# A change to a kernel

A Trainium2 kernel in raw Bass. Each change is traced through the code before it is run; then its result is given, and at the end why.

## The inputs

From the reference program:

~~~python
D_MODEL = 1024
BATCH = 1
SEQ = 512
DEPTH = 2
GRID_W = 64
CTX_LEN = 256
N_MIXERS = 4
RMS_EPS = 1e-6
D_FF = 4 * D_MODEL
GA_HEAD_DIM = 128
GA_N_HEADS = D_MODEL // GA_HEAD_DIM
GA_N_KV = 2
GA_GROUP = GA_N_HEADS // GA_N_KV
ROPE_THETA = 10000.0
Q_BLOCK = 128
HY_ORDER = 2
HY_SHORT = 3
HY_FILTER_HIDDEN = 64
HY_BANDS = 16
HY_EMB = 1 + 2 * HY_BANDS
HY_DECAY_SHORT = 0.3
HY_DECAY_LONG = 1.5
HY_TARGET = 1e-2
SSM_D_INNER = 2 * D_MODEL
SSM_HEAD_DIM = 64
SSM_N_HEADS = SSM_D_INNER // SSM_HEAD_DIM
SSM_GROUPS = 4
SSM_D_STATE = 128
SSM_CONV = 3
SSM_CHUNK = 128
SSM_GN = SSM_GROUPS * SSM_D_STATE
SSM_IN_DIM = 2 * SSM_D_INNER + 2 * SSM_GN + 2 * SSM_N_HEADS
NA_HEAD_DIM = 64
NA_N_HEADS = D_MODEL // NA_HEAD_DIM
NA_KH = 8
NA_KW = 16
kernel_name = 'hybrid_dit_interleaved_prefix_ctx'
~~~

The reference program's inputs, by name, type and shape:

~~~text
x: float32 [1, 512, 1024]
c: float32 [1, 1024]
ctx: float32 [1, 256, 1024]
c_ctx: float32 [1024]
ada_w: float32 [2, 1024, 6144]
ada_b: float32 [2, 6144]
norm_g: float32 [2, 4, 1024]
mlp_w1: float32 [2, 1024, 4096]
mlp_w2: float32 [2, 4096, 1024]
ga_w_in: float32 [1, 1024, 1536]
ga_q_gain: float32 [1, 128]
ga_k_gain: float32 [1, 128]
ga_w_out: float32 [1, 1024, 1024]
hy_w_in: float32 [1, 1024, 3072]
hy_conv_w: float32 [1, 3, 3072]
hy_conv_b: float32 [1, 3072]
hy_f_w1: float32 [1, 33, 64]
hy_f_b1: float32 [1, 64]
hy_f_w2: float32 [1, 64, 64]
hy_f_b2: float32 [1, 64]
hy_f_w3: float32 [1, 64, 4096]
hy_f_freq: float32 [1, 2, 64]
hy_skip: float32 [1, 2, 1024]
hy_w_out: float32 [1, 1024, 1024]
ssm_w_in: float32 [0, 1024, 5184]
ssm_conv_w: float32 [0, 3, 3072]
ssm_conv_b: float32 [0, 3072]
ssm_dt_bias: float32 [0, 2, 32]
ssm_a_log: float32 [0, 2, 32]
ssm_d: float32 [0, 32]
ssm_norm_g: float32 [0, 2048]
ssm_w_out: float32 [0, 2048, 1024]
na_w_in: float32 [0, 1024, 3072]
na_rpb: float32 [0, 16, 15, 31]
na_w_out: float32 [0, 1024, 1024]
~~~

## The kernel

This version passes the check below. Parts that the changes do not touch are left out, as marked.

~~~python
import math
from contextlib import ExitStack
import concourse.bass as bass
import concourse.mybir as mybir
import numpy as np
F32 = mybir.dt.float32
F32R = mybir.dt.float32r
ALU = mybir.AluOpType
ACT = mybir.ActivationFunctionType
AX = mybir.AxisListType
P = 128
D = 1024
KC = D // P
NT = 512
# ... lines 15 to 21 left out
QT = NT // P
# ... lines 23 to 26 left out
QUARTERS = 4
# ... lines 28 to 30 left out
UNIT_K = [QKV_ORDER.index(NH + g) for g in range(NKV)]
UNIT_V = [QKV_ORDER.index(NH + NKV + g) for g in range(NKV)]
OUT_UNITS = 8
MLP_UNITS = QUARTERS * 16
# ... lines 35 to 38 left out
U_HY = U_MLP0 + MLP_UNITS
# ... lines 40 to 44 left out
ADA_RING = 4
ADA_HEAD = 8
ADA_OUT = 24
ADA_ATT = 8
ADA_QUARTER = 16
ADA_ROWS = 80
C_G, C_AB, C_QG, C_KG = 0, 64, 160, 161
C_CW, C_CB, C_SK, C_F = 162, 234, 258, 274
NCOLS = 280
CE, CO, SE, SO, CEI, SEI = range(6)
# ... lines 55 to 58 left out
def build(nc, xT, ctxT, cT, cols, wpack, ahead, apack, fw1, fw2, fw3, featsT, decay, tables, consts, ropes, fdram, out):
    with ExitStack() as ctx:
        def sb(name, shape, dt=F32, stack=ctx):
            return stack.enter_context(nc.sbuf_tensor(name, shape, dt))
        def sem(name):
            return ctx.enter_context(nc.semaphore(name))
# ... lines 65 to 67 left out
        whi = sb("whi", [P, 4, D], F32R)
        wlo = sb("wlo", [P, 4, D], F32R)
        araw = sb("araw", [P, 2, D])
        x = sb("x", [P, KC, NT])
        hhi = sb("hhi", [P, KC, NT], F32R)
        hlo = sb("hlo", [P, KC, NT], F32R)
        ghi = sb("ghi", [P, KC, NT], F32R)
        glo = sb("glo", [P, KC, NT], F32R)
# ... lines 76 to 78 left out
        S = sb("scratch", [P, 12, NT])
        cst = sb("consts", [P, 2, P])
        col = sb("cols", [P, NCOLS])
# ... lines 82 to 89 left out
        asum = sb("asum", [P, ADA_QUARTER])
        qg = sb("qg", [P, 1])
        rq = sb("rq", [P, NH * QT])
        bmax = sb("bmax", [P, 2])
# ... lines 94 to 100 stand in the diff
        y = S[:, 0:KC, :]
        with ExitStack() as area:
            thi = sb("thi", [P, 6, NT], F32R, area)
# ... lines 104 to 123 left out
        with ExitStack() as area:
# ... lines 125 to 128 left out
            es = sb("es", [P, 4, NT], F32, area)
        with ExitStack() as area:
            sb("below2", [P, 12 * NT], F32, area)
            amore = sb("amore", [P, ADA_RING - 2, D], F32, area)
            crow1 = sb("crow1", [P, D], F32, area)
        AB = ctx.enter_context(nc.psum_tensor("bank01", [P, 2, NT], F32))
        B2 = ctx.enter_context(nc.psum_tensor("bank2", [P, NT], F32))
        B3 = ctx.enter_context(nc.psum_tensor("bank3", [P, NT], F32))
        SC = ctx.enter_context(nc.psum_tensor("bank45", [P, 2, NT], F32))
        SD = ctx.enter_context(nc.psum_tensor("bank67", [P, 2, NT], F32))
# ... lines 139 to 151 left out
        arow_in = [sem(f"arow_in{n}") for n in range(ADA_RING)]
# ... lines 153 to 157 left out
        root_done = sem("root_done")
# ... lines 159 to 164 left out
        xrow_done = sem("xrow_done")
        x_out = sem("x_out")
        first_hi = sem("first_hi")
# ... lines 168 to 173 stand in the diff
        relu_done = sem("relu_done")
        hi_done = sem("hi_done")
        lo_done = sem("lo_done")
        unit_done = sem("unit_done")
        evac_done = sem("evac_done")
# ... lines 179 to 181 left out
        ahead_in = [sem(f"ahead_in{n}") for n in range(ADA_RING)]
# ... lines 183 to 194 left out
        thi_done = sem("thi_done")
# ... lines 196 to 217 left out
        scaled_done = sem("scaled_done")
        x_done = sem("x_done")
        ht_done = sem("ht_done")
        hhi_done = sem("hhi_done")
        h_done = sem("h_done")
# ... lines 223 to 248 left out
        g_full = sem("g_full")
        ghi_done = sem("ghi_done")
        g_done = sem("g_done")
        centre_done = sem("centre_done")
        tap_done = sem("tap_done")
# ... lines 254 to 265 left out
        conv_done = sem("conv_done")
# ... lines 267 to 320 left out
        UNIT_RAW = (es[:, 0, :], tap2[:, 0, :])
        UNIT_TAPS = (es[:, 1, :], tap2[:, 1, :])
        SPEC = (S[:, 10, :], es[:, 2, :], S[:, 11, :], S[:, 8, :])
        XC, XC_, XS, XS_ = (S[:, 8 + n, :] for n in range(4))
        def jobs_of(t):
            return [(n, job) for n, job in enumerate(JOBS) if job[0] == t]
        NQ = NH * QT
# ... lines 328 to 338 stand in the diff
            at = 48 * BOUND[b][4] + BOUND[b][5]
            return mods[:, at:at + KC]
        FCOL = {n: C_F + n for n in range(4)}
        def f(ap):
            return ap.bitcast(F32)
# ... lines 344 to 346 left out
        def filter_weights(q, rows, tile=fs):
            at = 4 * (q % 2) + q // 2
# ... lines 349 to 363 left out
        def gcol(l, n, j):
            return gain[:, l, n, j:j + 1]
        def shift(l, t, j, v=0):
            return mods[:, 96 * v + 48 * l + t + j:96 * v + 48 * l + t + j + 1]
# ... lines 368 to 389 left out
        def _(sp):
# ... lines 391 to 446 left out
            def load_row(r, k, used=None, early=False):
                if used is not None:
                    sp.wait_ge(arow_done, used)
                sp.dma_start(arow_slot(k, early), apack[r]).then_inc(arow_in[k], 16)
            for r in range(ADA_ATT):
                load_row(r, r % ADA_RING, r - ADA_RING + 1 if r >= ADA_RING else None, True)
            for r in range(ADA_ATT, ADA_ATT + ADA_RING):
                if r == ADA_ATT + 2:
                    sp.wait_ge(olo_done, NQ // 2)
                load_row(r, r % ADA_RING, r - ADA_RING + 1)
            for j in range(OUT_UNITS):
                u = U_OUT0 + 5 + j
                load_unit(u, u % 2)
# ... lines 460 to 471 stand in the diff
            load_units(U_HY + 5, UNITS)
            for i in range(X_GROUPS):
                sp.wait_ge(x_done, 3 * X_GROUPS + i + 1)
# ... lines 475 to 480 left out
        def _(pool):
# ... lines 482 to 490 left out
            def x_add(i):
# ... lines 492 to 494 left out
                TTP(XSQ[0], XSQ[0], XSQ[i + 1], ALU.add).then_inc(xadd_done, 1)
# ... lines 496 to 568 left out
        def _(act):
            own = Own(act, own_act)
            A = nc.scalar.activation
            def prep(u, s, r):
                act.wait_ge(raw_in[r], (u - r) * 8 + 16)
                if not isinstance(u, int) or u >= 4:
                    act.wait_ge(unit_done, u - 3)
                A(whi[:, s, :], raw[:, r, :], ACT.Copy).then_inc(hi_done, 1)
# ... lines 577 to 688 left out
            for t in range(QKV_UNITS + 2):
# ... lines 690 to 696 left out
                for n, (_, ps, w, r, key, hi, lo) in jobs_of(t - 1):
                    act.wait_ge(job_ss, n + 1)
                    if key:
                        dst = root_of(n)
                    else:
                        h, w = UNIT_Q.index(t - 1), QT
                        dst = rq[:, h * QT:(h + 1) * QT]
# ... lines 704 to 758 left out
            A(crow1[:, :], crow, ACT.Copy).then_inc(crow_done, 1)
# ... lines 760 to 764 left out
            def out_units(u0, b):
# ... lines 766 to 769 left out
                for j in range(OUT_UNITS):
                    u = u0 + j
                    prep(u + AHEAD, (j + AHEAD) % 4, (j + AHEAD) % 2)
                    act.wait_ge(unit_done, u + 1)
                    y_square(b, j, AB[:, j % 2, :])
                    A(y[:, j, :], AB[:, j % 2, :], ACT.Copy, scale=gcol(b // 2, 1, j)).then_inc(evac_done, 1)
                    if b == 0 and j in (1, 3, 5):
                        third = j // 2
                        act.wait_ge(table2_in, 16 * (third + 1))
                        A(t2hi[:, 2 * third:2 * third + 2, :], S[:, 8:10, :], ACT.Copy).then_inc(thi_done, 1)
            def roots(m):
                act.wait_ge(col_done, m + 1)
                A(nroot[:, :], B2[:, 0:QT], ACT.Sqrt, scale=1.0 / D, bias=epst[:, 0:1]).then_inc(root_done, 1)
            def boundary(b):
# ... lines 784 to 796 stand in the diff
                        x_square(i)
                    for j in range(2 * i, 2 * i + 2):
# ... lines 799 to 838 stand in the diff
                    if first and j == 0:
                        act.wait_ge(unit_done, u0 + FIRST)
                    A(ghi[:, j, :], S[:, 10 + j % 2, :], ACT.Copy).then_inc(ghi_done, 1)
# ... lines 842 to 844 left out
                for j in range(8):
# ... lines 846 to 848 left out
                    if last:
                        act.wait_ge(evac_done, u + 1)
                        y_square(2 * l + 1, j, y[:, j, :])
                        act.wait_ge(ysq_done, KC * (2 * l + 1) + j + 1)
                        A(y[:, j, :], y[:, j, :], ACT.Copy, scale=gcol(l, 3, j)).then_inc(yg_done, 1)
            out_units(U_OUT0, 0)
            boundary(0)
            quarter(0, 0, first=True)
            with act.Fori(1, QUARTERS - 1) as q:
# ... lines 858 to 885 stand in the diff
                    A(zhi[:, tt, :], SCD[tt // 2][:, tt % 2, :], ACT.Copy).then_inc(zhi_done, 1)
            def skip(k):
                o, c = STAGES[k]
                for j in range(4 * c, 4 * c + 4):
                    A(y[:, j, :], y[:, j, :], ACT.Copy,
                      scale=col[:, C_SK + 8 * o + j:C_SK + 8 * o + j + 1]).then_inc(skip_done, 1)
            def odd_halves(m):
# ... lines 893 to 895 left out
                A(S[:, 9, :], SC[:, 1, :], ACT.Copy).then_inc(odd_done, 1)
                A(S[:, 10, :], SD[:, 1, :], ACT.Copy).then_inc(odd_done, 1)
            def spectrum_hi(m):
                if m % 2 == 0 and m:
                    act.wait_ge(inv_done, 2 * m)
# ... lines 901 to 914 stand in the diff
                    spectrum_hi(0)
                    hy_prep(6)
                    odd_halves(1)
                else:
                    hy_prep(n - 1)
                    skip(k)
                    hy_prep(n)
                    odd_halves(2 * k)
                    hy_prep(n + 1)
# ... lines 924 to 931 left out
            def z3_his(j):
                A(ghi[:, j, :], y[:, j, :], ACT.Copy).then_inc(z3_hi, 1)
            hy_prep(20)
            act.wait_ge(inv_done, 16)
            for i in range(4):
# ... lines 937 to 939 left out
                act.wait_ge(tap_done, 21 + i)
# ... lines 941 to 952 left out
        def _(dve):
            own = Own(dve, own_dve)
            TT = nc.vector.tensor_tensor
            STT = nc.vector.scalar_tensor_tensor
            TS = nc.vector.tensor_scalar
            def prep(u, s, r):
                dve.wait_ge(hi_done, u + 1)
                TT(wlo[:, s, :], raw[:, r, :], f(whi[:, s, :]), ALU.subtract).then_inc(lo_done, 1)
# ... lines 961 to 978 left out
            def modulation(b):
# ... lines 980 to 989 left out
                def scaled(dst, m, g, v=0):
                    at = 96 * v + 48 * l + 8 * m
                    return STT(dst, mods[:, at:at + 8], 1.0, col[:, C_G + 8 * g:C_G + 8 * g + 8], ALU.add, ALU.mult)
                def gated(m, n):
                    at = 48 * l + 8 * m
# ... lines 995 to 1030 left out
            def weight_sums(q):
                at = 4 * (q % 2) + q // 2
# ... lines 1033 to 1193 left out
            for n in range(NQ + 6):
                m = n - 2
                if 0 <= m < NQ:
# ... lines 1197 to 1200 left out
                    TS(PROB[m % 2], PROB[m % 2], rinv[:, m % 2:m % 2 + 1], None, ALU.mult).then_inc(p_done, 1)
                m = n - 3
                if 0 <= m < NQ:
                    dve.wait_ge(phi_done, m + 1)
                    at = slice((m % 2) * P, (m % 2 + 1) * P)
                    TT(plo[:, m // 2 % 2, :, at], turned(m).rearrange("p (b c) -> p b c", b=KT),
                       f(phi[:, m // 2 % 2, :, at]), ALU.subtract).then_inc(plo_done, 1)
# ... lines 1208 to 1215 left out
                if n < NQ and n % 4 == 3:
# ... lines 1217 to 1219 left out
                    ada_row(r % ADA_RING, r // ADA_RING + 1, mods[:, 16 + r:17 + r], True)
            def inverse(m):
                dve.wait_ge(root_done, m + 1)
                nc.vector.reciprocal(nroot[:, :], nroot[:, :]).then_inc(inverse_done, 1)
            def boundary(b):
                lo_, no_, ls, ts = BOUND[b][2:]
                if b < 3:
# ... lines 1227 to 1232 stand in the diff
                    dve.wait_ge(evac_done, (U_OUT0, U_OUT1)[b // 2] + KC)
                dve.wait_ge(row_done, b + 1)
# ... lines 1235 to 1258 stand in the diff
                    return
# ... lines 1260 to 1305 stand in the diff
                rows = 0 if l else ADA_QUARTER if not last else ADA_ROWS - ADA_OUT - (QUARTERS - 1) * ADA_QUARTER
                def modulate(s):
# ... lines 1308 to 1317 stand in the diff
                for j in range(8):
                    u = u0 + 8 + j
                    if not last or u + AHEAD < UNITS:
                        prep(u + AHEAD, (j + AHEAD) % 4, (j + AHEAD) % 2)
                    dve.wait_ge(unit_done, u + 1)
                    if first:
                        nc.vector.tensor_copy(y[:, j, :], AB[:, j % 2, :]).then_inc(evac_done, 1)
                    else:
                        if j == 0:
                            dve.wait_ge(evac_done, u0)
                        TT(y[:, j, :], y[:, j, :], AB[:, j % 2, :], ALU.add).then_inc(evac_done, 1)
                    modulate(8 + j)
                if rows:
                    dve.wait_ge(arow_done, ADA_OUT + ADA_QUARTER * q + rows)
                    at = 40 + ADA_QUARTER * q
                    TT(mods[:, bass.ds(at, rows)], asum[:, 0:rows],
                       col[:, bass.ds(C_AB + at, rows)], ALU.add).then_inc(bias_done, 1)
                    dve.wait_ge(bias_done, q + 1)
            modulation(1)
            dve.wait_ge(lo_done, U_OUT0 + AHEAD)
            dve.wait_ge(crow_done, 3)
            for j in range(OUT_UNITS):
# ... lines 1340 to 1342 left out
                if j in (1, 3, 5):
                    third = j // 2
                    at = slice(2 * third, 2 * third + 2)
                    dve.wait_ge(thi_done, 2 + third)
                    TT(t2lo[:, at, :], S[:, 8:10, :], f(t2hi[:, at, :]), ALU.subtract).then_inc(tlo_done, 1)
            modulation(2)
            boundary(0)
            quarter(0, 0, first=True)
            modulation(3)
            with dve.Fori(1, QUARTERS - 1) as q:
                quarter(0, q)
# ... lines 1354 to 1371 stand in the diff
            def hy_unit(n):
                taps(n)
                if n >= KC:
                    gate(n)
            def spectrum_sums(m):
# ... lines 1377 to 1379 left out
                c = own.mark(TT(XC, SC[:, 0, :], XC_, ALU.add))
# ... lines 1381 to 1403 left out
            def spectrum_ends(m):
                e2, e3 = es[:, 2, :], es[:, 3, :]
                TT(SPEC[0], e2, e3, ALU.add).then_inc(spec_full, 1)
                TT(SPEC[2], XC, XC_, ALU.add).then_inc(spec_full, 1)
# ... lines 1408 to 1411 left out
                for i, e in enumerate((0, 2, 1, 3)):
                    dve.wait_ge(spec_hi, 4 * m + i + 1)
                    TT(glo[:, 2 * e + m % 2, :], SPEC[e], f(ghi[:, 2 * e + m % 2, :]),
                       ALU.subtract).then_inc(spec_lo, 1)
# ... lines 1416 to 1427 stand in the diff
                    TT(zlo[:, tt, :], SCD[tt // 2][:, tt % 2, :], f(zhi[:, tt, :]), ALU.subtract).then_inc(zlo_done, 1)
            def conv(k, i):
                j = 4 * STAGES[k][1] + i
                dve.wait_ge(inv_done, 4 * k + i + 1)
                dve.wait_ge(skip_done, 4 * k + i + 1)
                v = y[:, j, :].rearrange("p (m two) -> p two m", two=2)
                STT(v, (B2, B3)[i % 2][:, :].rearrange("p (two m) -> p two m", two=2), 1.0 / 512, v,
                    ALU.mult, ALU.add).then_inc(conv_done, 1)
# ... lines 1436 to 1445 stand in the diff
            hy_unit(6)
            spectrum_ends(0)
            hy_prep(6)
            spectrum_sums(1)
            hy_unit(7)
# ... lines 1451 to 1504 left out
        def _(pe):
            mm = nc.tensor.matmul
            def mm3(o, lh, ll, rh, rl, first, last):
                mm(o, lh, rh, start=first, stop=False)
                mm(o, lh, rl, start=False, stop=False)
                return mm(o, ll, rh, start=False, stop=last)
            def unit_ready(u, evacs=None):
                pe.wait_ge(hi_done, u + 1)
                pe.wait_ge(lo_done, u + 1)
                if evacs is not None:
                    pe.wait_ge(evac_done, evacs)
                elif not isinstance(u, int) or u >= 2:
                    pe.wait_ge(evac_done, u - 1)
            def unit(u, s, o, hi, lo, chunk_ready=None, evacs=None):
                unit_ready(u, evacs)
                for k in range(KC):
                    if chunk_ready:
                        chunk_ready(k)
                    w = slice(k * P, (k + 1) * P)
                    ins = mm3(o, whi[:, s, w], wlo[:, s, w], hi[:, k, :], lo[:, k, :], k == 0, k == KC - 1)
                return ins
# ... lines 1526 to 1568 left out
            def filter_dft(m):
# ... lines 1570 to 1574 left out
                for n, pair in enumerate(((CE, CO), (SE, SO))):
# ... lines 1576 to 1583 left out
                    for i, kind in enumerate(pair):
                        at = 4 * n + 2 * i
# ... lines 1586 to 1615 left out
            for t in range(QKV_UNITS + 2):
# ... lines 1617 to 1624 left out
                elif t < QKV_UNITS:
                    first = t == UNIT_K[0]
# ... lines 1627 to 1667 left out
            for n in range(NQ + 5):
# ... lines 1669 to 1689 left out
                if n == 1:
                    pe.wait_ge(cdiag_done, KC)
                    mm(B2[:, :], ones, S[:, 4, :], start=True, stop=True)
                    mm(B3[:, :], ones, S[:, 5, :], start=True, stop=True).then_inc(csum_done, 1)
                if n >= 5:
                    prob_values((n - 5) // 2, (n - 5) % 2)
            def square_column(o, src, first, last):
                if first:
                    mm(o, ones[0:FH, :], ident[0:FH, P - QT:P], start=True, stop=False)
                for c in range(QT):
                    ins = mm(o[:, c:c + 1], src[:, c * P:(c + 1) * P], ones[:, 0:1], start=False,
                             stop=last and c == QT - 1)
                return ins
            def root_rows(m):
                pe.wait_ge(inverse_done, m + 1)
                for c in range(QT):
                    ins = mm(B3[:, c * P:(c + 1) * P], nroot[:, c:c + 1].to_broadcast([P, P]), ident, start=True,
                             stop=True)
                ins.then_inc(row_done, 1)
# ... lines 1709 to 1742 stand in the diff
                pe.wait_ge(xacc_done, XADDS * (b + 1))
                square_column(XCOLS, S[:, 11, :], False, True).then_inc(xcol_done, 1)
            def x_rows(b):
                pe.wait_ge(xinverse_done, b + 1)
                for c in range(QT):
                    ins = mm(XROWS[:, c * P:(c + 1) * P], xroot[:, c:c + 1].to_broadcast([P, P]), ident, start=True,
                             stop=True)
                ins.then_inc(xrow_done, 1)
            def first_units(b):
                u0 = NEXT_UNIT[b]
# ... lines 1753 to 1770 stand in the diff
                products(1, (5, 6))
                x_rows(b)
# ... lines 1773 to 1783 stand in the diff
                        unit(u0 + 4 * i + s, s, AB[:, s % 2, :], hi, lo,
                             ready if s == 0 else None).then_inc(unit_done, 1)
            def quarter(l, q, first=False):
                u0 = (U_MLP0, U_MLP1)[l] + 16 * q
# ... lines 1788 to 1796 stand in the diff
            pe.wait_ge(plo_done, NQ)
            out_units(U_OUT0, hhi, hlo, lambda k: pe.wait_ge(olo_done, NQ // 2))
            boundary(0)
            quarter(0, 0, first=True)
            with pe.Fori(1, QUARTERS) as q:
                quarter(0, q)
            boundary(1)
# ... lines 1804 to 1817 stand in the diff
                        at = tt // 2 + 256 * (tt % 2)
                        ins = nc.tensor.transpose(SCD[tt // 2][:, tt % 2, i * P:(i + 1) * P],
                                                  y[:, 4 * STAGES[k][1] + i, at:at + 255:2], ident)
                        if i == 3:
                            ins.then_inc(zt_done, 1)
            def forward(k, ft):
# ... lines 1824 to 1828 left out
                for kind, bank in ((CE, SC[:, 0, :]), (CO, SC[:, 1, :]), (SE, SD[:, 0, :]), (SO, SD[:, 1, :])):
                    at = 2 if kind in (CO, SO) else 0
# ... lines 1831 to 1835 left out
            def inverse(k, i):
                if i == 0:
                    pe.wait_ge(spec_lo, 8 * k + 8)
                if 4 * k + i >= 2:
                    pe.wait_ge(conv_done, 4 * k + i - 1)
                bank = (B2, B3)[i % 2]
# ... lines 1842 to 1957 left out
~~~

## The check

Each version is built for the chip and then run in the instruction-level simulator with its race detector on. The run must end, and the outputs must be finite and agree with the reference within bounds. A version can fail by a data race, a semaphore race, a deadlock, NaN or inf, wrong values, a read of memory that it has not written, or a refusal by the build. The simulator fills memory that was never written with NaN and refuses most reads of bytes that still belong to an earlier tile. The race detector takes semaphore waits and drains, with what follows from them, as order. Queue order serves between TensorE's matmuls and transposes, except in the row-tile case below; on another engine it does not order a compute instruction's write after an earlier compute instruction's read, whatever the distance. It also counts as data races, when nothing orders them, two engines on one PSUM bank and 32-partition quadrant, reads included; two matmuls from different row tiles of one tiling mode into one bank and quadrant; and two Pool instructions in which different Q7 cores both read or both write the same 16 partitions, the cores being counted from each operand's start partition. A wait on an engine's compute instruction covers its earlier compute instructions. Most reads of SBUF or PSUM bytes last written under another tensor's name are refused, padding included.

## Change 1, to the kernel above

~~~diff
--- before.py
+++ after.py
@@ -94,7 +94,7 @@
         nroot = sb("nroot", [P, QT])
         xroot = sb("xroot", [P, QT])
         shs = sb("shs", [P, KC, 2], F32R)
-        shc = sb("shc", [P, 4])
+        shc = sb("shc", [P, 6])
         epst = sb("eps", [P, 1])
         tap2 = sb("tap2", [P, 2, NT])
         ident, ones = (cst[:, n, :] for n in range(2))
@@ -168,6 +168,8 @@
         first_lo = sem("first_lo")
         shift_hi = sem("shift_hi")
         shift_lo = sem("shift_lo")
+        shiftrow_done = sem("shiftrow_done")
+        shiftline_done = sem("shiftline_done")
         shiftcol_done = sem("shiftcol_done")
         shift_done = sem("shift_done")
         xspread_done = sem("xspread_done")
@@ -328,11 +330,21 @@
         STAGES = [(0, 0), (0, 1), (1, 0), (1, 1)]
         BOUND = [(0, 1, 0, 2, 0, 24), (0, 3, 1, 0, 1, 0), (1, 1, 1, 2, 1, 24), (1, 3, None, None, None, None)]
         NEXT_UNIT = (U_MLP0, U_HY, U_MLP1)
-        FIRST = 4
-        FIRST_BANKS = (AB[:, 0, :], AB[:, 1, :], SC[:, 0, :], B2[:, :], B3[:, :])
+        FIRST, CHUNKED = 6, 4
+        FIRST_BANKS = (AB[:, 0, :], AB[:, 1, :], SC[:, 0, :], B2[:, :], B3[:, :], AB[:, 1, :])
+        SHIFT_SETS = ((0, CHUNKED), (CHUNKED, FIRST))
         X_GROUPS = 4
         XADDS = KC - 2
-        XCOLS, XROWS, XSPREAD, SHIFTS = SD[:, 0, 0:QT], SD[:, 1, :], es[:, 3, :], SC[:, 1, 0:2 * 4]
+        XCOLS, XROWS, XSPREAD = SD[:, 0, 0:QT], SD[:, 1, :], es[:, 3, :]
+        SHIFT_ROW, SHIFT_LINE = SC[0:2, 1, :], es[0:2, 2, :]
+        SHIFT_COLS = SC[:, 1, 0:2 * CHUNKED]
+        NORMED = amore[:, :, :].rearrange("p a (b n) -> p (a b) n", b=2)
+        def normed(b, j):
+            return NORMED[:, j % 4, :] if b == 1 else y[:, j, :]
+        def first_value(b, i):
+            if b == 1:
+                return UNIT_RAW[i % 2]
+            return S[:, 8 + i, :] if i < 2 else y[:, i, :]
         def operand_base(b):
             return 2 * KC + KC * b
         def shifts(b):
@@ -460,12 +472,12 @@
                 for r in range(2 * j + ADA_ATT + ADA_RING, 2 * j + ADA_ATT + ADA_RING + 2):
                     load_row(r, r % ADA_RING, r - ADA_RING + 1)
             def load_quarter(q, rows):
-                for s in range(17):
+                for s in range(18):
                     if s < 16:
                         load_unit(U_MLP0 + 5 + 16 * q + s, (s + 1) % 2)
-                    if 1 <= s <= rows:
-                        r = ADA_OUT + ADA_QUARTER * q + s - 1
-                        load_row(r + ADA_RING, (s - 1) % ADA_RING, r + 1)
+                    if 2 <= s <= rows + 1:
+                        r = ADA_OUT + ADA_QUARTER * q + s - 2
+                        load_row(r + ADA_RING, (s - 2) % ADA_RING, r + 1)
             with sp.Fori(0, QUARTERS - 1) as q:
                 load_quarter(q, ADA_QUARTER)
             load_quarter(QUARTERS - 1, ADA_ROWS - ADA_RING - ADA_OUT - (QUARTERS - 1) * ADA_QUARTER)
@@ -784,13 +796,24 @@
                 if b < 3:
                     act.wait_ge(mod_done, (3, 5, 5)[b])
                     A(shs[:, :, 0], shifts(b), ACT.Copy).then_inc(shift_hi, 1)
-                roots(b)
                 if b == 3:
+                    roots(b)
                     return
                 u0 = NEXT_UNIT[b]
                 prep(u0 + 3, 3, 1)
+                roots(b)
                 def x_square(i):
                     A(y[:, 2 * i:2 * i + 2, :], x[:, 2 * i:2 * i + 2, :], ACT.Square).then_inc(xsquare_done, 1)
+                def shift_line(n):
+                    act.wait_ge(shiftrow_done, 2 * b + n + 1)
+                    i0, i1 = SHIFT_SETS[n]
+                    at = slice(0, (i1 - i0) * P)
+                    A(SHIFT_LINE[:, at], SHIFT_ROW[:, at], ACT.Copy).then_inc(shiftline_done, 1)
+                def normed_his(js):
+                    for j in js:
+                        act.wait_ge(ht_done, operand_base(b) + j + 1)
+                        A(hhi[:, j, :], normed(b, j), ACT.Identity,
+                          bias=shift(BOUND[b][4], BOUND[b][5], j)).then_inc(hhi_done, 1)
                 for i in range(X_GROUPS):
                     act.wait_ge(x_done, X_GROUPS * b + i + 1)
                     if i == 3:
@@ -799,40 +822,60 @@
                         A(ghi[:, j, :], x[:, j, :], ACT.Copy, scale=gcol(*BOUND[b][2:4], j)).then_inc(first_hi, 1)
                     if i < 3:
                         x_square(i)
+                    if i == 0:
+                        shift_line(0)
                 act.wait_ge(xcol_done, b + 1)
                 A(xroot[:, :], XCOLS, ACT.Sqrt, scale=1.0 / D, bias=epst[:, 0:1]).then_inc(xroot_done, 1)
                 prep(u0 + 4, 0, 0)
                 act.wait_ge(xrow_done, b + 1)
                 A(XSPREAD, XROWS, ACT.Copy).then_inc(xspread_done, 1)
-                for j in range(KC):
-                    act.wait_ge(ht_done, operand_base(b) + j + 1)
-                    A(hhi[:, j, :], y[:, j, :], ACT.Identity,
-                      bias=shift(BOUND[b][4], BOUND[b][5], j)).then_inc(hhi_done, 1)
-                    if j == 2:
-                        prep(u0 + 5, 1, 1)
-                    if j == 5:
-                        prep(u0 + 6, 2, 0)
+                if b == 1:
+                    hy_first(0)
+                    hy_first(1)
+                    prep(u0 + 5, 1, 1)
+                    hy_first(2)
+                    hy_first(3)
+                    normed_his(range(4))
+                    prep(u0 + 6, 2, 0)
+                    normed_his(range(4, KC))
+                    shift_line(1)
+                    return
+                normed_his(range(2))
+                prep(u0 + 5, 1, 1)
+                normed_his(range(2, 6))
+                prep(u0 + 6, 2, 0)
+                normed_his(range(6, KC))
+                shift_line(1)
+                prep(u0 + 7, 3, 1)
+            def hy_centre(n):
+                centre = y[:, n, :] if n < KC else UNIT_TAPS[n % 2]
+                A(centre, UNIT_RAW[n % 2], ACT.Identity, scale=col[:, C_CW + 24 + n:C_CW + 25 + n],
+                  bias=col[:, C_CB + n:C_CB + n + 1]).then_inc(centre_done, 1)
+            def hy_first(n):
+                act.wait_ge(evac_done, U_HY + n + 1)
+                act.wait_ge(shift_done, 2 + n // CHUNKED + 1)
+                own(A(UNIT_RAW[n % 2], UNIT_RAW[n % 2], ACT.Identity, bias=shc[:, n:n + 1]))
+                hy_centre(n)
             def quarter(l, q, first=False, last=False):
                 u0 = (U_MLP0, U_MLP1)[l] + 16 * q
                 c0 = l * 32 + 8 * q
                 for j in range(8):
-                    if not first or j >= 4:
+                    if not first or j >= 5:
                         prep(u0 + j + AHEAD, (j + AHEAD) % 4, (j + AHEAD) % 2)
                     if j >= 2:
                         act.wait_ge(g_done, c0 + j - 1)
                     elif not first:
                         act.wait_ge(evac_done, u0)
                         act.wait_ge(g_done, c0)
-                    relu = S[:, 8 + j % 2, :]
+                    relu = first_value(2 * l, j) if first and j < FIRST else S[:, 8 + j % 2, :]
                     if first and j < FIRST:
                         act.wait_ge(evac_done, u0 + j + 1)
-                        act.wait_ge(shift_done, 4 * l + (2 if j == 3 else 1))
+                        act.wait_ge(shift_done, 4 * l + j // CHUNKED + 1)
                         A(relu, relu, ACT.Relu, bias=shc[:, j:j + 1]).then_inc(relu_done, 1)
                         act.wait_ge(relu_done, FIRST * l + j + 1)
                     else:
                         act.wait_ge(unit_done, u0 + j + 1)
-                        bank = FIRST_BANKS[j] if first and j == FIRST else AB[:, j % 2, :]
-                        A(relu, bank, ACT.Relu).then_inc(evac_done, 1)
+                        A(relu, AB[:, j % 2, :], ACT.Relu).then_inc(evac_done, 1)
                         act.wait_ge(evac_done, u0 + j + 1)
                     A(S[:, 10 + j % 2, :], relu, ACT.Square).then_inc(g_full, 1)
                     act.wait_ge(g_full, c0 + j + 1)
@@ -858,28 +901,17 @@
                 quarter(0, q)
             quarter(0, QUARTERS - 1, last=True)
             boundary(1)
-            def hy_centre(n):
-                centre = y[:, n, :] if n < KC else UNIT_TAPS[n % 2]
-                A(centre, UNIT_RAW[n % 2], ACT.Identity, scale=col[:, C_CW + 24 + n:C_CW + 25 + n],
-                  bias=col[:, C_CB + n:C_CB + n + 1]).then_inc(centre_done, 1)
             def hy_unit(n):
                 u = U_HY + n
                 act.wait_ge(unit_done, u + 1)
                 if n >= 2:
                     act.wait_ge(tap_done, n - 1)
-                bank = FIRST_BANKS[n] if n == FIRST else AB[:, n % 2, :]
-                A(UNIT_RAW[n % 2], bank, ACT.Copy).then_inc(evac_done, 1)
+                A(UNIT_RAW[n % 2], AB[:, n % 2, :], ACT.Copy).then_inc(evac_done, 1)
                 act.wait_ge(evac_done, u + 1)
                 hy_centre(n)
             def hy_prep(n):
                 u = U_HY + n + AHEAD
                 prep(u, u % 4, u % 2)
-            act.wait_ge(h_done, operand_base(1) + KC)
-            for n in range(FIRST):
-                act.wait_ge(evac_done, U_HY + n + 1)
-                act.wait_ge(shift_done, 2 + (2 if n == 3 else 1))
-                own(A(UNIT_RAW[n % 2], UNIT_RAW[n % 2], ACT.Identity, bias=shc[:, n:n + 1]))
-                hy_centre(n)
             def z_hi(k):
                 for tt in range(4):
                     act.wait_ge(zt_done, 4 * k + tt + 1)
@@ -901,14 +933,15 @@
                 for i, e in enumerate((0, 2, 1, 3)):
                     act.wait_ge(spec_full, 4 * m + i + 1)
                     A(ghi[:, 2 * e + m % 2, :], SPEC[e], ACT.Copy).then_inc(spec_hi, 1)
-            hy_prep(4)
-            hy_unit(4)
+            act.wait_ge(h_done, operand_base(1) + KC)
             for k in range(4):
                 z_hi(k)
                 n = 4 * (k + 1)
                 if k == 0:
+                    hy_prep(4)
+                    hy_first(4)
+                    hy_first(5)
                     skip(0)
-                    hy_unit(5)
                     hy_prep(5)
                     odd_halves(0)
                     hy_unit(6)
@@ -1227,6 +1260,8 @@
                     dve.wait_ge(shift_hi, b + 1)
                     TT(shs[:, :, 1], shifts(b), f(shs[:, :, 0]), ALU.subtract).then_inc(shift_lo, 1)
                 inverse(b)
+                if b < 3:
+                    prep(NEXT_UNIT[b] + 3, 3, 1)
                 if b % 2:
                     dve.wait_ge(yg_done, KC * (b // 2 + 1))
                 else:
@@ -1235,24 +1270,38 @@
                 def group(i):
                     js = slice(2 * i, 2 * i + 2)
                     rows = B3[:, :].unsqueeze(1).broadcast_to([P, 2, NT])
-                    TT(y[:, js, :], y[:, js, :], rows, ALU.mult).then_inc(scaled_done, 1)
+                    if i:
+                        dve.wait_ge(x_done, X_GROUPS * b + i)
+                    TT(SD[:, :, :], y[:, js, :], rows, ALU.mult).then_inc(scaled_done, 1)
                     dve.wait_ge(scaled_done, X_GROUPS * b + i + 1)
-                    TT(x[:, js, :], x[:, js, :], y[:, js, :], ALU.add).then_inc(x_done, 1)
+                    TT(x[:, js, :], x[:, js, :], SD[:, :, :], ALU.add).then_inc(x_done, 1)
                 def first_part(j):
                     dve.wait_ge(first_hi, KC * b + j + 1)
                     dve.wait_ge(x_done, X_GROUPS * b + j // 2 + 1)
                     STT(glo[:, j, :], x[:, j, :], gcol(lo_, no_, j), f(ghi[:, j, :]), ALU.mult,
                         ALU.subtract).then_inc(first_lo, 1)
-                def shift_sums(i0, i1):
-                    dve.wait_ge(shiftcol_done, 2 * b + i1 - 2)
-                    nc.vector.tensor_reduce(out=shc[:, i0:i1], in_=SHIFTS[:, 2 * i0:2 * i1].rearrange("p (a b) -> p a b", b=2),
+                def shift_sums(n):
+                    dve.wait_ge(shiftcol_done, 2 * b + n + 1)
+                    i0, i1 = SHIFT_SETS[n]
+                    nc.vector.tensor_reduce(out=shc[:, i0:i1],
+                                            in_=SHIFT_COLS[:, 0:2 * (i1 - i0)].rearrange("p (a b) -> p a b", b=2),
                                             op=ALU.add, axis=AX.X).then_inc(shift_done, 1)
-                def scaled_part(j):
-                    STT(y[:, j, :], x[:, j, :], gcol(lo_, no_, j), XSPREAD, ALU.mult, ALU.mult).then_inc(ht_done, 1)
+                def normed_part(j):
+                    if b == 1 and j >= 4:
+                        dve.wait_ge(h_done, operand_base(b) + j - 3)
+                    STT(normed(b, j), x[:, j, :], gcol(lo_, no_, j), XSPREAD, ALU.mult, ALU.mult).then_inc(ht_done, 1)
                 def low_part(j):
                     dve.wait_ge(hhi_done, operand_base(b) + j + 1)
-                    STT(hlo[:, j, :], y[:, j, :], shift(ls, ts, j), f(hhi[:, j, :]), ALU.add,
+                    STT(hlo[:, j, :], normed(b, j), shift(ls, ts, j), f(hhi[:, j, :]), ALU.add,
                         ALU.subtract).then_inc(h_done, 1)
+                def normed_parts(extras):
+                    for j in range(KC + 1):
+                        if j < KC:
+                            normed_part(j)
+                        if j:
+                            low_part(j - 1)
+                        if j in extras:
+                            extras[j]()
                 if b == 3:
                     for i in range(X_GROUPS):
                         group(i)
@@ -1260,46 +1309,59 @@
                 u0 = NEXT_UNIT[b]
                 group(0)
                 first_part(0)
-                prep(u0 + 3, 3, 1)
                 first_part(1)
                 group(1)
                 first_part(2)
                 group(2)
                 first_part(3)
                 group(3)
-                shift_sums(0, 3)
+                shift_sums(0)
                 for j in range(4, KC):
                     first_part(j)
                 dve.wait_ge(xroot_done, b + 1)
                 nc.vector.reciprocal(xroot[:, :], xroot[:, :]).then_inc(xinverse_done, 1)
                 prep(u0 + 4, 0, 0)
                 dve.wait_ge(xspread_done, b + 1)
-                for j in range(KC + 1):
-                    if j < KC:
-                        scaled_part(j)
-                    if j:
-                        low_part(j - 1)
-                    if j == 3:
-                        first_evac(b, 0)
-                    if j == 4:
-                        prep(u0 + 5, 1, 1)
-                    if j == 5:
-                        first_evac(b, 1)
-                    if j == 7:
-                        prep(u0 + 6, 2, 0)
-                shift_sums(3, 4)
+                if b == 1:
+                    first_evac(1, 0)
+                    first_evac(1, 1)
+                    taps(0)
+                    first_evac(1, 2)
+                    taps(1)
+                    prep(u0 + 5, 1, 1)
+                    first_evac(1, 3)
+                    taps(2)
+                    taps(3)
+                    normed_parts({4: lambda: prep(u0 + 6, 2, 0)})
+                    shift_sums(1)
+                    first_evac(1, 4)
+                    first_evac(1, 5)
+                    return
+                normed_parts({2: lambda: prep(u0 + 5, 1, 1), 4: lambda: first_evac(b, 0),
+                              5: lambda: first_evac(b, 1), 6: lambda: prep(u0 + 6, 2, 0)})
+                prep(u0 + 7, 3, 1)
+                for i in range(2, 5):
+                    first_evac(b, i)
+                shift_sums(1)
+                first_evac(b, 5)
             def first_evac(b, i):
                 dve.wait_ge(unit_done, NEXT_UNIT[b] + i + 1)
                 dve.wait_ge(xspread_done, b + 1)
-                if b == 1:
-                    if i >= 2:
-                        dve.wait_ge(tap_done, i - 1)
-                    dst = UNIT_RAW[i % 2]
+                if b == 1 and i >= 2:
+                    dve.wait_ge(tap_done, i - 1)
+                TT(first_value(b, i), FIRST_BANKS[i], XSPREAD, ALU.mult).then_inc(evac_done, 1)
+            def taps(n):
+                dve.wait_ge(centre_done, n + 1)
+                raw_unit = UNIT_RAW[n % 2]
+                dst = y[:, n, :] if n < KC else UNIT_TAPS[n % 2]
+                own(STT(dst[:, 1:NT], raw_unit[:, 0:NT - 1], col[:, C_CW + n:C_CW + n + 1], dst[:, 1:NT],
+                        ALU.mult, ALU.add))
+                ins = STT(dst[:, 0:NT - 1], raw_unit[:, 1:NT], col[:, C_CW + 48 + n:C_CW + 49 + n], dst[:, 0:NT - 1],
+                          ALU.mult, ALU.add)
+                if n < KC:
+                    ins.then_inc(tap_done, 1)
                 else:
-                    if i >= 2:
-                        dve.wait_ge(g_full, 16 * b + i - 1)
-                    dst = S[:, 8 + i % 2, :]
-                TT(dst, FIRST_BANKS[i], XSPREAD, ALU.mult).then_inc(evac_done, 1)
+                    own(ins)
             def quarter(l, q, first=False, last=False):
                 u0 = (U_MLP0, U_MLP1)[l] + 16 * q
                 c0 = l * 32 + 8 * q
@@ -1308,10 +1370,8 @@
                     if s < rows:
                         ada_row(s % ADA_RING, 7 + 4 * q + s // ADA_RING, asum[:, s:s + 1])
                 for j in range(8):
-                    if not first or j >= 4:
+                    if not first or j >= 5:
                         prep(u0 + j + AHEAD, (j + AHEAD) % 4, (j + AHEAD) % 2)
-                    if first and j < 2:
-                        first_evac(2 * l, j + 2)
                     dve.wait_ge(ghi_done, c0 + j + 1)
                     TT(glo[:, j, :], S[:, 10 + j % 2, :], f(ghi[:, j, :]), ALU.subtract).then_inc(g_done, 1)
                     modulate(j)
@@ -1354,18 +1414,6 @@
             quarter(0, QUARTERS - 1, last=True)
             modulation(4)
             boundary(1)
-            def taps(n):
-                dve.wait_ge(centre_done, n + 1)
-                raw_unit = UNIT_RAW[n % 2]
-                dst = y[:, n, :] if n < KC else UNIT_TAPS[n % 2]
-                own(STT(dst[:, 1:NT], raw_unit[:, 0:NT - 1], col[:, C_CW + n:C_CW + n + 1], dst[:, 1:NT],
-                        ALU.mult, ALU.add))
-                ins = STT(dst[:, 0:NT - 1], raw_unit[:, 1:NT], col[:, C_CW + 48 + n:C_CW + 49 + n], dst[:, 0:NT - 1],
-                          ALU.mult, ALU.add)
-                if n < KC:
-                    ins.then_inc(tap_done, 1)
-                else:
-                    own(ins)
             def gate(n):
                 dve.wait_ge(conv_done, n - 7)
                 TT(y[:, n % KC, :], y[:, n % KC, :], UNIT_TAPS[n % 2], ALU.mult).then_inc(tap_done, 1)
@@ -1416,12 +1464,6 @@
             def hy_prep(n):
                 u = U_HY + n + AHEAD
                 prep(u, u % 4, u % 2)
-            taps(0)
-            first_evac(1, 2)
-            taps(1)
-            first_evac(1, 3)
-            taps(2)
-            taps(3)
             def z_los(k):
                 for tt in range(4):
                     dve.wait_ge(zhi_done, 4 * k + tt + 1)
@@ -1436,10 +1478,10 @@
             def z3_los(j):
                 dve.wait_ge(z3_hi, 2 * (j % 4) + j // 4 + 1)
                 TT(glo[:, j, :], y[:, j, :], f(ghi[:, j, :]), ALU.subtract).then_inc(z3_lo, 1)
+            z_los(0)
             hy_prep(4)
-            hy_unit(4)
-            z_los(0)
-            hy_unit(5)
+            taps(4)
+            taps(5)
             hy_prep(5)
             spectrum_sums(0)
             spectrum_products(0)
@@ -1709,34 +1751,39 @@
             def keep_busy(n):
                 for i in range(n):
                     mm(SC[:, 0, :], t2hi[:, 0, 0:P], t2hi[:, 1 + i % 5, :], start=True, stop=True)
-            def shift_column(b, i, ks):
-                for k in ks:
+            def shift_rows(b, n):
+                i0, i1 = SHIFT_SETS[n]
+                s0, w0 = i0 % 4, i1 - i0
+                for k in range(KC):
                     w = slice(k * P, (k + 1) * P)
-                    mm(SHIFTS[:, 2 * i:2 * i + 2], whi[:, i, w], shs[:, k, :], start=k == 0, stop=False)
-                    ins = mm(SHIFTS[:, 2 * i:2 * i + 2], wlo[:, i, w], shs[:, k, :], start=False, stop=k == KC - 1)
-                return ins
+                    for part in (whi, wlo):
+                        ins = mm(SHIFT_ROW[:, 0:w0 * P], shs[:, k, :], part[:, s0:s0 + w0, w],
+                                 start=k == 0 and part is whi, stop=k == KC - 1 and part is wlo)
+                ins.then_inc(shiftrow_done, 1)
+            def shift_columns(b, n):
+                i0, i1 = SHIFT_SETS[n]
+                pe.wait_ge(shiftline_done, 2 * b + n + 1)
+                for i in range(i1 - i0):
+                    ins = nc.tensor.transpose(SHIFT_COLS[:, 2 * i:2 * i + 2], SHIFT_LINE[:, i * P:(i + 1) * P],
+                                              cst[0:2, 0, 0:2])
+                ins.then_inc(shiftcol_done, 1)
             def boundary(b):
-                if b < 3:
-                    pe.wait_ge(shift_lo, b + 1)
-                    pe.wait_ge(hi_done, NEXT_UNIT[b] + 3)
-                    pe.wait_ge(lo_done, NEXT_UNIT[b] + 3)
-                    if b == 2:
-                        pe.wait_ge(conv_done, 16)
-                    shift_column(b, 0, range(0, 4))
-                else:
-                    keep_busy(3)
+                if b == 0:
+                    pe.wait_ge(thi_done, 4)
+                keep_busy(3)
                 pe.wait_ge(yacc_done, (KC - 2) * (b + 1))
+                if b == 2:
+                    pe.wait_ge(conv_done, 16)
                 square_column(B2[:, 0:QT], S[:, 11, :], True, False)
                 pe.wait_ge(ysq_done, KC * (b + 1))
                 square_column(B2[:, 0:QT], S[:, 10, :], False, True).then_inc(col_done, 1)
-                if b < 3:
-                    shift_column(b, 0, range(4, KC))
-                else:
-                    keep_busy(3)
+                keep_busy(3)
                 root_rows(b)
                 if b < 3:
-                    shift_column(b, 1, range(KC))
-                    shift_column(b, 2, range(KC)).then_inc(shiftcol_done, 1)
+                    pe.wait_ge(shift_lo, b + 1)
+                    pe.wait_ge(hi_done, NEXT_UNIT[b] + CHUNKED)
+                    pe.wait_ge(lo_done, NEXT_UNIT[b] + CHUNKED)
+                    shift_rows(b, 0)
             def x_columns(b):
                 pe.wait_ge(xsquare_done, X_GROUPS * (b + 1))
                 square_column(XCOLS, y[:, KC - 1, :], True, False)
@@ -1753,18 +1800,17 @@
                 def products(i, ks):
                     for k in ks:
                         w = slice(k * P, (k + 1) * P)
-                        ins = mm3(FIRST_BANKS[i], whi[:, i, w], wlo[:, i, w], ghi[:, k, :], glo[:, k, :], k == 0,
+                        ins = mm3(FIRST_BANKS[i], whi[:, i % 4, w], wlo[:, i % 4, w], ghi[:, k, :], glo[:, k, :], k == 0,
                                   k == KC - 1)
                     return ins
                 pe.wait_ge(evac_done, u0)
+                pe.wait_ge(root_done, b + 1)
                 for k in range(5):
                     pe.wait_ge(first_lo, KC * b + k + 1)
-                    for i in range(FIRST):
-                        if k == 0 and i == 3:
-                            pe.wait_ge(hi_done, u0 + FIRST)
-                            pe.wait_ge(lo_done, u0 + FIRST)
-                            pe.wait_ge(root_done, b + 1)
+                    for i in range(CHUNKED):
                         products(i, (k,))
+                    if k == 0:
+                        shift_columns(b, 0)
                 pe.wait_ge(first_lo, KC * (b + 1))
                 products(0, (5, 6, 7)).then_inc(unit_done, 1)
                 x_columns(b)
@@ -1773,11 +1819,15 @@
                 products(1, (7,)).then_inc(unit_done, 1)
                 products(2, (5, 6, 7)).then_inc(unit_done, 1)
                 products(3, (5, 6, 7)).then_inc(unit_done, 1)
+                pe.wait_ge(scaled_done, X_GROUPS * (b + 1))
+                unit_ready(u0 + 4, u0)
+                products(4, range(KC)).then_inc(unit_done, 1)
+                unit_ready(u0 + 5, u0 + 2)
                 pe.wait_ge(shift_done, 2 * b + 1)
-                shift_column(b, 3, range(KC)).then_inc(shiftcol_done, 1)
-                pe.wait_ge(scaled_done, X_GROUPS * (b + 1))
-                unit(u0 + FIRST, 0, FIRST_BANKS[FIRST], hhi, hlo,
-                     lambda k: pe.wait_ge(h_done, operand_base(b) + k + 1), u0).then_inc(unit_done, 1)
+                shift_rows(b, 1)
+                products(5, range(0, 4))
+                shift_columns(b, 1)
+                products(5, range(4, KC)).then_inc(unit_done, 1)
             def out_units(u0, hi, lo, ready):
                 with pe.Fori(0, OUT_UNITS // 4) as i:
                     for s in range(4):
@@ -1788,9 +1838,11 @@
                 c0 = l * 32 + 8 * q
                 if first:
                     first_units(2 * l)
-                for j in range(FIRST + 1 if first else 0, 8):
+                for j in range(FIRST if first else 0, 8):
+                    normed = first and j == FIRST
                     unit(u0 + j, j % 4, AB[:, j % 2, :], hhi, hlo,
-                         evacs=u0 + 2 if first and j < 7 else None).then_inc(unit_done, 1)
+                         (lambda k: pe.wait_ge(h_done, operand_base(2 * l) + k + 1)) if normed else None,
+                         u0 + 2 if normed else None).then_inc(unit_done, 1)
                 for j in range(8):
                     unit(u0 + 8 + j, j % 4, AB[:, j % 2, :], ghi, glo,
                          (lambda k: pe.wait_ge(g_done, c0 + k + 1)) if j == 0 else None).then_inc(unit_done, 1)
@@ -1804,14 +1856,14 @@
             def hy_unit(n):
                 u = U_HY + n
                 unit(u, u % 4, AB[:, n % 2, :], hhi, hlo,
-                     evacs=U_HY + 2 if n in (5, 6) else None).then_inc(unit_done, 1)
+                     (lambda k: pe.wait_ge(h_done, operand_base(1) + k + 1)) if n == FIRST else None,
+                     U_HY + 2 if n == FIRST else None).then_inc(unit_done, 1)
             first_units(1)
-            hy_unit(5)
             def transposes(k):
                 if k:
                     pe.wait_ge(spec_free, 2 * k)
                 else:
-                    pe.wait_ge(evac_done, U_HY + FIRST)
+                    pe.wait_ge(evac_done, U_HY + CHUNKED)
                 for i in range(4):
                     pe.wait_ge(tap_done, 4 * k + i + 1)
                     for tt in range(4):
~~~

### Trace

1. The diff, in order.
 - `shc` becomes [P, 6]; semaphores `shiftrow_done` and `shiftline_done` are added.
 - `FIRST` goes from 4 to 6 and `CHUNKED = 4`. `FIRST_BANKS` gains AB[:,1]; `SHIFT_ROW` and `SHIFT_COLS` lie in SC[:,1], `SHIFT_LINE` in es[0:2,2], `NORMED` in amore. `first_value` uses S[:,8..9], y[:,2..5] or UNIT_RAW.
 - SP: row loads move one step later.
 - ACT: the order of `prep(u0+3)`, `shift_line`, `normed_his`, `hy_first`, and the z_hi(0) position.
 - DVE: `group` now goes through SD; also `shift_sums(n)`, `normed_parts`, `first_evac`, and `taps` moved into boundary(1).
 - PE: `shift_rows`, `shift_columns`, `keep_busy` at every boundary, products 4 and 5 from ghi/glo, and `transposes(0)` waiting `evac_done, U_HY + CHUNKED`.

2. SP. In load_quarter, iteration s=2 first loads U_MLP0+7 and then waits for row 24 (`arow_done` 25). DVE needs raw units up to u0+7 before modulate(0). Those are loaded by s=2, ahead of that wait. For modulate(s), s>=4, row 24+s is loaded at iteration s-2, after unit u0+s+3, which DVE has already prepared by then. The last trip has rows=4, so s=2..5. No cycle.

3. `group` through SD. `TT(SD, y, rows)` has one PSUM input (B3), and the add has one (SD); fp32 output. Group i waits `x_done` 4b+i, so the earlier read of SD ends first. PE writes XCOLS only after `xsquare_done` 4(b+1), whose last squares wait `x_done` 4b+4. Closed.

4. `keep_busy` writes SC[:,0]. At b=0, `thi_done` 4 covers t2hi. At b=2 the `conv_done` 16 wait now follows the first keep_busy. Are older SC readers still open? If the second output projection takes z3 operands, these follow the convolutions on DVE; its readiness line is left out. Nothing printed shows a fault here.

5. Weight slots under the extra shift rows. shift_rows(b,1) reads slots 0 and 1 after products(4). prep(u0+8) refills slot 0 and its only wait on PE is `unit_done` u0+5, which products(4) alone satisfies. Can it overwrite early? In quarter(first), that prep is at j=5, after j=4 waited `shift_done` 4l+2, which follows shift_columns(b,1). For b=1, hy_prep(5) follows hy_first(5), which waits `shift_done` 4. Closed.

6. first_evac into y[:,2..5] for b=0 and 2. DVE reads y in low_part and then writes the same bytes; queue order alone does not serve. ACT shift_line(1) follows `ht_done` base+8, set by normed_part(7), which is issued after low_part(5). ACT prep(u0+7) comes next, and DVE's prep(u0+7) waits its hi_done. That chain covers low_part(0..5) before first_evac(2). ACT's own reads are covered by `hhi_done`. Closed.

7. NORMED at b=1. Slot j%4 is rewritten at j=4 only after `h_done` base+1, at j=7 after base+4. The ada rows end with `arow_done` 80, waited in the last quarter. ACT's z_hi(0) waits `h_done` base+8. Whether amore lies over other live tensors is decided by left-out lines.

8. Progress at b=1. DVE runs first_evac 0 and 1, taps(0), first_evac 2, taps(1), prep(u0+5), first_evac 3, taps 2 and 3. ACT supplies centre 1 and 2, then prep u0+5, then centre 3 and 4. normed_parts' extra at j=4 needs ACT prep(u0+6), after normed_his(0..3), for which four ht have arrived. PE's unit 5 needs `evac_done` u0+2 and `lo_done` u0+6, both earlier. No deadlock.

9. The new operands. shift_rows at set 0 streams [128,4,128], 512 columns, into two partitions of one bank; set 1 streams 256. The transposes take [2,128] with a 2x2 identity and give [128,2] fp32. SHIFT_LINE is written by ACT before PE reads it, through `shiftline_done`. The sums read columns 0:8 and then 0:4. One output stays within one bank, as the Trainium skill's PSUM page requires.

10. Reuse of bank 5 (SC[:,1]) inside a boundary. shift_rows(b,1) waits `shift_done` 2b+1, so the set 0 columns have been read. What orders the next writer after the set 1 read? At b=1 the set 1 columns are read on DVE by `shift_sums(1)`, which waits `shiftcol_done` 4 and increments `shift_done` to 4.

11. PE then finishes products(5) and, with `hy_unit(5)` removed, leaves first_units(1). `transposes(0)` writes `SCD[tt // 2][:, tt % 2, ...]`; tt=1 with i=0 is SC[:,1,0:128], covering columns 0:4 of SHIFT_COLS in every partition. Its waits are `evac_done, U_HY + CHUNKED`, that is U_HY+4, and `tap_done` 1..4.

12. Where do these increments come from in DVE order? The order is first_evac(1,3), which makes `evac_done` U_HY+4; taps(2); taps(3), which makes `tap_done` 4; normed_parts; shift_sums(1); first_evac(1,4). Both thresholds are met before shift_sums(1) is issued. Before the change, `shift_sums(3, 4)` stood ahead of first_evac(1,2) and (1,3), so the same U_HY+4 covered the read.

13. Could another PE wait close it? Within first_units, the last wait is for `shiftline_done` 4, from ACT, before the columns are written. hy_unit(6), if it ran first, waits `evac_done` U_HY+2 and `h_done` base+8; low_part(7), which gives the latter, still precedes shift_sums(1). hy_unit(7) would wait for U_HY+6, but its weights come from hy_prep(4), which ACT issues after z_hi(0) waited `zt_done` 1..4, so transposes(0) must come before it. The PE sequence after line 1842 is left out; no printed line orders the write after the read.

14. Distance on the PE queue, twelve matmuls of products(5), is no order against DVE. The PSUM page states that bank hazards are guarded by bank and quadrant, and that a TensorE write against a VectorE read in one bank and quadrant collides.

15. Weighing. Steps 2 to 9 show no certain failure; the hidden layout of amore and the builder's view of the 3-D moving operand are small risks. Step 12 leaves the transpose's write to SC[:,1] and the DVE read in shift_sums(1) unordered at boundary 1 on every schedule. The forecast is a data race on bank 5.

Verdict before the run: it fails with a data race (chance of passing: 7 in 100).

### Result

The version failed with a data race.

~~~text
PsumBankConflict: PSUM bank conflict (core 0): DVE READ(bank45) and the earlier PE WRITE(bank45) both use PSUM bank 5, partitions 0-31, and nothing orders them: the earlier instruction is PE instruction #3441 and engine DVE is only synchronized with PE instructions through #3423.
Prior Instruction I-8713 :  PE Matmult out=[dt.float32@bank45_set+640:[[1024, 128], [1, 128]]] in=[dt.float32@consts_set:[[256, 128], [1, 128]], dt.float32@scratch_set+768:[[6144, 128], [2, 128]]] start_tensor_calc=True stop_tensor_calc=True is_transpose=True tile_size=(128, 128) tile_position=(0, 0) 
Current Instruction I-4516 : DVE TensorReduce wait:S[shiftcol_done]>=4 out=[dt.float32@shc_set+4:[[6, 128], [1, 2]]] in=[dt.float32@bank45_set+512:[[1024, 128], [2, 2], [1, 2]]] op=AluOpType.add axis=AxisListType.X  update:S[shift_done]++1
~~~

## Trying a fix

Step 12 found this: the PE write at `bank45_set+640` is the transpose of `transposes(0)` with i=1, tt=1, and the DVE `TensorReduce` waiting `shiftcol_done` 4 is `shift_sums(1)`. The repair must order that read, which raises `shift_done` to 4, before the transposes.

~~~diff
--- before.py
+++ after.py
@@ -1865,4 +1865,5 @@
                 else:
                     pe.wait_ge(evac_done, U_HY + CHUNKED)
+                    pe.wait_ge(shift_done, 4)
                 for i in range(4):
                     pe.wait_ge(tap_done, 4 * k + i + 1)
~~~

`shift_done` gains two per boundary, all on DVE, so 4 at boundary 1 means the second read of bank 5 has ended. Its inputs, `shiftrow_done` and `shiftcol_done`, come from `first_units(1)`, already issued by PE, and ACT reaches `shift_line(1)` before `z_hi(0)`, so no cycle forms. The remaining risk is a second fault behind this one, in the hidden memory layout or the unprinted PE order. Chance of passing: 77 in 100.

The patched version passed the check.

The run confirms that `pe.wait_ge(shift_done, 4)` closes the race and that no second fault or deadlock lay behind it; the patched version was not run on a chip. The patch cures the fault. It adds only the wait for the end of `shift_sums(1)`. `transposes(0)` already came after the last `normed_part`, because `shift_columns(1, 1)` waits for `shift_line(1)`, which ACT issues after `ht_done` base+8. The overlap given up is therefore at most with `low_part(6)`, `low_part(7)` and `shift_sums(1)`. The rest of the change stays in place.

## Why change 1 failed

The rule, from the check's text and the Trainium skill's PSUM page, is that two engines' accesses to one bank and quadrant, unless both are sure to be apart for another reason that the check counts, need an order from semaphore waits or drains and what follows from them. Before the change, `shift_sums(3, 4)` stood ahead of `first_evac(1, 2)` and `first_evac(1, 3)` on DVE, so the wait for U_HY+4 covered the read as well.

That page makes it a chip hazard too: `PSUM_COLLISION` and wrong reads, or sums of transposed data.

The trace in hindsight. The forecast of the trace was right. Steps 11 and 12 decided it, and both hold. Step 11 picked `i` = 0, the message names `i` = 1; both write bank 5 and both were unordered. The twelve matmuls of step 14 and the six transposes up to the one named make the message's gap, 3441 - 3423 = 18.

Steps 4 and 7 rested on left-out lines, and step 13 left the PE code after its last printed line open. The patched version keeps the `keep_busy` order, `NORMED` in amore and the 3-D moving operand, and it passed, which settles the doubts about those three for the check. The gap of 18 settles step 13's, since it leaves `transposes(0)` directly after `products(5, range(4, KC))`.

To carry over. When a late PSUM read is moved behind the increments that used to prove it done, recheck each later access to that bank by another engine: its old wait thresholds may now be met before the read is issued.
